# Hybrid trunk: windowed attention, state-space mixing, dilated attention and feed-forward blocks

A Trainium2 kernel in Tile, and a series of changes to it. Each change is traced through the code, then its result is given.

`run` walks a plan of weight pieces: each piece of a `Unit` is fetched on the sync queue into one of four `wraw` slots, `Seven` keeps its blocks in `w4` slots, and Scalar and Vector split every piece into float32r parts `whi` and `wlo`. TensorE forms three products per k tile, high by high, high by low and low by high, into pairs of `accs` banks, while `Seven` objects form a two-by-two block product from seven multiplications. Norms, softmax, convolution and the state-space steps are generators queued with `side` and advanced between k tiles, each `yield` asking for a wait. They draw on 29 `w4` slots of `work` and on four `aux` PSUM banks. These waits and the labels in `done`, reached through `need` and `until`, fix the order in which instructions are written, and from that order the data dependencies and slot releases follow.

## The inputs

The reference program's inputs, by name, type and shape:

~~~text
x: float32 [1, 256, 2048]
norm_mix: float32 [2, 2048]
norm_ffn: float32 [2, 2048]
w_up: float32 [2, 2048, 8192]
w_down: float32 [2, 8192, 2048]
ab_w_in: float32 [1, 2048, 6432]
ab_q_norm: float32 [1, 64]
ab_k_norm: float32 [1, 64]
ab_sinks: float32 [1, 16]
ab_conv_w: float32 [1, 4, 3072]
ab_conv_b: float32 [1, 3072]
ab_dt_bias: float32 [1, 32]
ab_a_log: float32 [1, 32]
ab_d_skip: float32 [1, 32]
ab_gate_norm: float32 [1, 2048]
ab_w_out: float32 [1, 3072, 2048]
c_w_qkv: float32 [1, 2048, 6144]
c_q_norm: float32 [1, 64]
c_k_norm: float32 [1, 64]
c_w_o: float32 [1, 2048, 2048]
~~~

## The kernel

This version passes the check below. Parts that the changes do not touch are left out, as marked.

~~~python
from contextlib import ExitStack
import concourse.bass as bass
import concourse.tile as tile
from concourse import mybir
from concourse._compat import with_exitstack
F32 = mybir.dt.float32
F32R = mybir.dt.float32r
I32 = mybir.dt.int32
AF = mybir.ActivationFunctionType
OP = mybir.AluOpType
AX = mybir.AxisListType
D = 2048
T = 256
FF = 4 * D
EPS = 1e-5
NEG = -1e30
KD = D // 128
W = 512
KC = 2
NS = D // W
AQ, AK, AV, AZ, AX0, AB, AC, ADT = 0, 1024, 1152, 1280, 3328, 5376, 5888, 6400
R_MIX, R_FFN, R_GATE, R_CB, R_QK = 0, 32, 64, 80, 104
C_ID, C_TRI, C_CB, C_M0, C_M1, C_N1 = 0, 128, 256, 384, 768, 1152
C_ALL = 1536
R_ALL = 108
RAW = 4
AHEAD = 3
FREE = 1100.0
HEAVY = 1200.0
LIMIT = 1200.0
CAP = (2, 2, 2, 3)
XZ = ((0, 0), (1, 0), (0, 1), (2, 0), (1, 1), (3, 0), (2, 1), (3, 1))
@with_exitstack
def trunk(ctx: ExitStack, tc: tile.TileContext, x, norm_mix, norm_ffn, w_up, w_down, ab_w_in, ab_q_norm,
# ... lines 35 to 37 left out
    consts = ctx.enter_context(tc.tile_pool(name="consts", bufs=1))
    wpool = ctx.enter_context(tc.tile_pool(name="weights", bufs=4))
    work = ctx.enter_context(tc.tile_pool(name="work", bufs=29))
    small = ctx.enter_context(tc.tile_pool(name="small", bufs=4))
    accs = ctx.enter_context(tc.tile_pool(name="accs", bufs=4, space=bass.MemoryType.PSUM))
    auxs = ctx.enter_context(tc.tile_pool(name="auxs", bufs=4, space=bass.MemoryType.PSUM))
    dram = ctx.enter_context(tc.tile_pool(name="dram", bufs=1, space=bass.MemoryType.DRAM))
# ... lines 45 to 47 left out
        def __init__(self, engine, name, fixed, each):
            self.engine, self.name, self.fixed, self.each = engine, name, fixed, each
        def __getattr__(self, op):
            f = getattr(self.engine, op)
            def call(out, *a, **k):
                n = 1
                for d in out.shape[1:]:
                    n *= d
                spent[self.name] += self.fixed + n * self.each * (0.5 if op == "tensor_scalar" else 1)
                return f(out, *a, **k)
            return call
    V, S, PE = Engine(nc.vector, "V", 90, 1.04), Engine(nc.scalar, "S", 240, 0.83), Engine(nc.tensor, "PE", 0, 0.84)
    def slot(name):
        return work.tile([128, 4, T], F32R, name=name, tag="w4")
    def w4(shape, name):
        return work.tile(shape, F32, name=name, tag="w4")
    def aux(name):
        return auxs.tile([128, W], F32, name=name, tag="aux")
    def f32(ap):
        return ap.bitcast(F32)
    nc.scalar.preload_act_table(AF.Exp)
    cst = consts.tile([128, C_ALL], F32, name="cst")
# ... lines 70 to 73 left out
    res = consts.tile([128, 2, D], F32, name="res")
    xt = x.rearrange("b (t p) d -> p (b t) d", p=128)
    def load_x(j):
        nc.sync.dma_start(res[:, :, j * W:(j + 1) * W], xt[:, :, j * W:(j + 1) * W])
    gains = consts.tile([128, R_ALL], F32, name="gains")
    ones = consts.tile([128, 128], F32, name="ones")
# ... lines 80 to 93 left out
    def rows(ap, n, name):
        t = consts.tile([128, n], F32, name=name)
        nc.gpsimd.dma_start(t, bass.AP(tensor=ap.tensor, offset=ap.offset, ap=[[0, 128], [1, n]]))
        return t
# ... lines 98 to 106 left out
    cwT = consts.tile([128, 96], F32, name="cwT")
    def params():
        yield 16
        p = aux("pp")
        PE.transpose(p[:, :108], par, ident[:108, :108])
        PE.transpose(p[:, 128:224], cw, ident[:96, :96])
        V.tensor_copy(gains[:, R_FFN:], p[:, R_FFN:R_ALL])
        V.tensor_copy(cwT, p[:, 128:224])
        yield 4
    tasks = []
    done = set()
    clock = [0]
    def side(gen, label=None):
        tasks.append([clock[0], gen, label])
    def step(forced=False, skip=()):
# ... lines 122 to 150 left out
    def need(label):
        while label not in done:
            assert step(True) or label in done, label
    def until(label):
        while label not in done:
            yield None
    def free(ps):
        done.add(id(ps))
    def rsqrt(v, scale, shape, name):
        a = small.tile(shape, F32, name=name + "a", tag="rs_a")
        y = small.tile(shape, F32, name=name + "y", tag="rs_y")
        t = small.tile(shape, F32, name=name + "t", tag="rs_t")
        V.tensor_scalar(a, v, scale, EPS, op0=OP.mult, op1=OP.add)
        V.tensor_scalar(t.bitcast(I32), a.bitcast(I32), 1, None, op0=OP.logical_shift_right)
        V.tensor_scalar(y.bitcast(I32), t.bitcast(I32), -1.0, float(0x5F3759DF), op0=OP.mult, op1=OP.add)
        for _ in range(3):
            V.tensor_tensor(t, y, y, op=OP.mult)
            V.scalar_tensor_tensor(t, t, -0.5, a, op0=OP.mult, op1=OP.mult)
            V.scalar_tensor_tensor(y, t, 1.5, y, op0=OP.add, op1=OP.mult)
        return y
    def split(hi, lo, src, gain=None):
        if gain is None:
            S.activation(hi, src, AF.Copy)
            V.tensor_tensor(lo, src, f32(hi), op=OP.subtract)
        else:
            S.activation(hi, src, AF.Copy, scale=gain)
            V.scalar_tensor_tensor(lo, src, gain, f32(hi), op0=OP.mult, op1=OP.subtract)
    plan = []
    class Unit:
        def __init__(self, segs, ktiles, after, flip=False, needs={}, mark=None):
            self.segs, self.ktiles, self.after, self.flip, self.needs, self.mark = segs, ktiles, after, flip, needs, mark
            self.n = sum(s[2] for s in segs)
            self.pieces = [(self, c) for c in range(0, len(ktiles), KC)]
    def unit(*a, **k):
        plan.extend(Unit(*a, **k).pieces)
    SEVEN = (("P1", "a", "11"), ("P2", "b", "21"), ("Q6", "a", "t2"), ("Q7", "c", "12"), ("Q5", "a", "11"),
             ("Q4", "c", "21"), ("Q3", "a", "22"))
    LOADS = {"P1": ("11",), "P2": ("21", "12", "22")}
    SUMS = {"Q6": ("t2", "11", "22"), "Q4": ("21", "21", "t2")}
    class Seven:
        def __init__(self, w, rows, c0, kts, operands, to, needs, mark):
            self.w, self.rows, self.c0, self.operands, self.to, self.needs, self.mark = \
                w, rows, c0, operands, to, needs, mark
            self.halves = kts // KC
            self.raw, self.bank = {}, {}
            self.pieces = [(self, (p, h)) for p in range(7) for h in range(self.halves)]
        def tile(self, b, h):
            self.raw[b, h] = t = work.tile([128, KC, W], F32, name="sraw", tag="w4")
            return t
        def fetch(self, p, h):
            for b in LOADS.get(SEVEN[p][0], ()):
                r, c = self.rows[int(b[0]) - 1] + h * KC, self.c0 + (int(b[1]) - 1) * W
                nc.sync.dma_start(self.tile(b, h),
                                  self.w[r * 128:(r + KC) * 128, c:c + W].rearrange("(k p) c -> p k c", p=128))
        def add(self, p, h):
            if SEVEN[p][0] in SUMS:
                o, x, y = SUMS[SEVEN[p][0]]
                x, y = self.raw[x, h], self.raw[y, h]
                V.tensor_tensor(self.raw[o, h] if o != "t2" else self.tile(o, h), x, y, op=OP.add)
        def accumulate(self, p, h):
            o = {"P1": ("11", 0), "P2": ("12", 1)}.get(SEVEN[p][0])
            if o is not None:
                r, c = self.rows[o[1]] + h * KC, self.c0 + W
                nc.gpsimd.dma_start(self.raw[o[0], h],
                                    self.w[r * 128:(r + KC) * 128, c:c + W].rearrange("(k p) c -> p k c", p=128),
                                    accum_op=OP.add)
        def source(self, p, h):
            return self.raw[SEVEN[p][2], h]
        def evict(self, p):
            name, b, _ = SEVEN[p]
            t, j, op = {"P1": (0, 0, OP.add), "P2": (0, 0, OP.add), "Q6": (1, 0, OP.add), "Q7": (1, 1, OP.subtract),
                        "Q5": (1, 1, OP.subtract), "Q4": (1, 0, OP.add), "Q3": (0, 1, OP.subtract)}[name]
            r = self.to[t][j]
            V.tensor_tensor(r, r, self.bank[b], op=op)
    def run():
        todo = plan
        raws, parts = {}, {}
        def fetch(i):
            if i >= len(todo):
                return
            u, c = todo[i]
            if isinstance(u, Seven):
                u.fetch(*c)
                return
            kt = u.ktiles[c][0]
            raws[i] = raw = wpool.tile([128, KC, u.n], F32, name="wraw", bufs=RAW)
            o = 0
            for w, c0, m in u.segs:
                nc.sync.dma_start(raw[:, :, o:o + m],
                                  w[kt * 128:(kt + KC) * 128, c0:c0 + m].rearrange("(k p) c -> p k c", p=128))
                o += m
        def add(i):
            if i < len(todo) and isinstance(todo[i][0], Seven):
                todo[i][0].add(*todo[i][1])
        def high(i):
            if i < len(todo):
                u, c = todo[i]
                if isinstance(u, Seven):
                    raws[i] = u.source(*c)
                raw = raws[i]
                hi = wpool.tile([128, KC, raw.shape[2]], F32R, name="whi", bufs=AHEAD + 2)
                S.activation(hi, raw, AF.Copy)
                parts[i] = [hi]
        def low(i):
            if i < len(todo):
                raw = raws.pop(i)
                lo = wpool.tile([128, KC, raw.shape[2]], F32R, name="wlo", bufs=AHEAD + 1)
                V.tensor_tensor(lo, raw, f32(parts[i][0]), op=OP.subtract)
                parts[i].append(lo)
                u, c = todo[i]
                if isinstance(u, Seven):
                    u.accumulate(*c)
        for i in range(RAW):
            if i % 2 == 0:
                load_x(i // 2)
            fetch(i)
        for i in range(AHEAD):
            high(i)
            low(i)
            if i == 0:
                need(todo[0][0].needs[0])
            if i % 2 == 0:
                load_x(2 + i // 2)
            fetch(RAW + i)
        high(AHEAD)
        pending = []
        before = ps = None
        kept, held = [], []
        for i, (u, c) in enumerate(todo):
            if i:
                low(i + AHEAD - 1)
                fetch(i + AHEAD - 1 + RAW)
                high(i + AHEAD)
                add(i + AHEAD + 1)
            if i == 4:
                nc.sync.dma_start(cst[:, C_TRI:], shapes[:, C_TRI:])
            for f in pending:
                f()
            pending = []
            hi, lo = parts.pop(i)
            if isinstance(u, Seven):
                p, h = c
                name, b, _ = SEVEN[p]
                if p in u.needs and h == 0:
                    need(u.needs[p])
                new = b not in u.bank
                if new:
                    u.bank[b] = aux("sp")
                sp = u.bank[b]
                xh, xl, t0 = u.operands(name)
                tick(True)
                for k in range(KC):
                    q = h * KC + k
                    wh, wl = xh[:, q, t0:t0 + 128], xl[:, q, t0:t0 + 128]
                    PE.matmul(sp, wh, hi[:, k], start=new and k == 0, stop=False, skip_group_check=True)
                    PE.matmul(sp, wh, lo[:, k], start=False, stop=False, skip_group_check=True)
                    PE.matmul(sp, wl, hi[:, k], start=False, stop=q == u.halves * KC - 1, skip_group_check=True)
                if h == u.halves - 1:
                    pending.append(lambda u=u, p=p: u.evict(p))
                    if p == 6:
                        done.add(u.mark)
                continue
            segs, ktiles, flip, n = u.segs, u.ktiles, u.flip, u.n
            if c == 0:
                if before is not None:
                    need(before)
                before = ps and id(ps)
                ps = [accs.tile([128, W], F32, name="acc") for _ in range(2)]
                kept.append(ps)
            if c in u.needs:
                need(u.needs[c])
            end = i == len(todo) - 1
            for k in range(KC):
                tick()
                first, last = c + k == 0, c + k == len(ktiles) - 1
                xh, xl, j = ktiles[c + k][1]()
                xh, xl = xh[:, j], xl[:, j]
                if flip:
                    for b in range(n // 128):
                        o = ps[b // 2][:, (b % 2) * T:(b % 2 + 1) * T]
                        wh, wl = hi[:, k, b * 128:(b + 1) * 128], lo[:, k, b * 128:(b + 1) * 128]
                        PE.matmul(o, wh, xh, start=first and b % 2 == 0, stop=False, skip_group_check=True)
                        PE.matmul(o, wh, xl, start=False, stop=False, skip_group_check=True)
                        PE.matmul(o, wl, xh, start=False, stop=last, skip_group_check=True)
                else:
                    rows = [(t, k, xh, xl) for t in range(2)]
                    if end:
                        held += rows
                        rows = sorted(held, key=lambda r: r[:2]) if last else []
                    for t, q, xh, xl in rows:
                        o = ps[t][:, :n]
                        h, l = xh[:, t * 128:(t + 1) * 128], xl[:, t * 128:(t + 1) * 128]
                        PE.matmul(o, h, hi[:, q], start=first, stop=False)
                        PE.matmul(o, h, lo[:, q], start=False, stop=False)
                        PE.matmul(o, l, hi[:, q], start=False, stop=last and q == k)
            if c + KC >= len(ktiles):
                pending.append(lambda u=u, ps=ps: u.after(ps))
                if u.mark is not None:
                    done.add(u.mark)
        for f in pending:
            f()
    class Norm:
        def __init__(self, row, rowwise):
            self.row, self.rowwise = row, rowwise
            self.ss = small.tile([128, 2, NS], F32, name="ss", tag="ss", bufs=2)
            self.hi, self.lo = [None] * NS, [None] * NS
        def ktiles(self):
            return [(k, lambda k=k: (self.hi[k // 4], self.lo[k // 4], k % 4)) for k in range(KD)]
        def needs(self):
            return {4 * j: ("hT", self.row, j) for j in range(NS)}
        def stripe(self, j, wait=3):
            if wait:
                yield wait
            self.hi[j], self.lo[j] = slot("hThi"), slot("hTlo")
            ps = []
            for a in range(2):
                p = aux("xT")
                for b in range(2):
                    kt = 4 * j + 2 * a + b
                    for t in range(2):
                        PE.transpose(p[:, b * T + t * 128:b * T + (t + 1) * 128],
                                     res[:, t, kt * 128:(kt + 1) * 128], ident)
                ps.append(p)
                yield 2
            for a in range(2):
                for b in range(2):
                    g = gains[:, self.row + 4 * j + 2 * a + b:self.row + 4 * j + 2 * a + b + 1]
                    S.activation(self.hi[j][:, 2 * a + b], ps[a][:, b * T:(b + 1) * T], AF.Copy, scale=g)
                for b in range(2):
                    g = gains[:, self.row + 4 * j + 2 * a + b:self.row + 4 * j + 2 * a + b + 1]
                    V.scalar_tensor_tensor(self.lo[j][:, 2 * a + b], ps[a][:, b * T:(b + 1) * T], g,
                                           f32(self.hi[j][:, 2 * a + b]), op0=OP.mult, op1=OP.subtract)
                yield 2
        def squares(self, j, wait):
            yield wait + 1
            for t in range(2):
                junk = w4([128, W], "junk")
                S.activation(junk, res[:, t, j * W:(j + 1) * W], AF.Square, accum_out=self.ss[:, t, j:j + 1])
            yield 2
        def factors(self):
            for j in range(NS):
                yield from until(("ss", self.row, j))
            s = small.tile([128, 2], F32, name="sst", tag="sst")
            V.tensor_reduce(s, self.ss, axis=AX.X, op=OP.add)
            y = rsqrt(s, 1.0 / D, [128, 2], "n")
            self.rs = consts.tile([128, 2], F32, name=f"rs{self.row}")
            V.tensor_copy(self.rs, y)
            yield 2
            if self.rowwise:
                d = small.tile([128, T], F32, name="diag", tag="diag", bufs=1)
                for t in range(2):
                    V.tensor_scalar(d[:, t * 128:(t + 1) * 128], ident, self.rs[:, t:t + 1], None, op0=OP.mult)
                yield 8
                p = aux("rsb")
                PE.matmul(p[:, :T], ones, d, start=True, stop=True)
                yield 1
                self.rsb = small.tile([128, T], F32, name="rsb", tag="rsb", bufs=2)
                V.tensor_copy(self.rsb, p[:, :T])
                yield 1
        def begin(self, j, wait=3):
            side(self.stripe(j, wait), ("hT", self.row, j))
            self.rest(j, wait)
        def rest(self, j, wait):
            side(self.squares(j, wait), ("ss", self.row, j))
            if j == NS - 1:
                side(self.factors(), ("rs", self.row))
        def rs_at(self, t):
            return self.rs[:, t:t + 1]
        def rsb2(self):
            return self.rsb[:, None, :].to_broadcast([128, 2, T])
    def head_norm(nm, ps, n, name):
        yield from until(("rs", nm.row))
        sq = w4([128, 2, n * 64], name + "sq")
        for t in range(2):
            S.activation(sq[:, t], ps[t][:, :n * 64], AF.Square, scale=nm.rs_at(t))
        yield 2
        s = small.tile([128, 2, n], F32, name=name + "s", tag="hn_s")
        V.tensor_reduce(s, sq.rearrange("p t (h e) -> p t h e", e=64), axis=AX.X, op=OP.add)
        y = rsqrt(s, 1.0 / 64, [128, 2, n], name)
        f = small.tile([128, 2, n], F32, name=name + "f", tag="hn_f")
        V.tensor_tensor(f, y, nm.rs[:, :, None].to_broadcast([128, 2, n]), op=OP.mult)
        yield 2
        return f
    def heads_T(nm, ps, gain, name, box):
        f = yield from head_norm(nm, ps, 8, name)
        qn = w4([128, 2, W], name + "n")
        for t in range(2):
            V.tensor_tensor(qn[:, t].rearrange("p (h e) -> p h e", e=64),
                            ps[t].rearrange("p (h e) -> p h e", e=64),
                            f[:, t, :, None].to_broadcast([128, 8, 64]), op=OP.mult)
        free(ps)
        yield 6
        qT = w4([128, 4, T], name + "T")
        for a in range(2):
            p = aux(name + "p")
            for b in range(2):
                for t in range(2):
                    PE.transpose(p[:, b * T + t * 128:b * T + (t + 1) * 128],
                                 qn[:, t, (2 * a + b) * 128:(2 * a + b + 1) * 128], ident)
            yield 1
            S.activation(qT[:, 2 * a:2 * a + 2], p.rearrange("p (b t) -> p b t", b=2), AF.Copy,
                         scale=gains[:, gain:gain + 1])
            yield 2
        box.append(qT)
        yield 1
    BL = ((0, 128), (128, 384))
    def pair(b, pre, first, qT, kT, vs, hi, lo, mask, mult=None, sink=None, post=None):
# ... lines 458 to 462 left out
        for h in range(2):
# ... lines 464 to 466 left out
            PE.matmul(p[:, 128:384], qT[r, b, 128:256], kT[r, :], start=True, stop=True)
            sc.append(p)
        yield 1
        sm = w4([128, 2, 384], "sm")
        m = small.tile([128, 4], F32, name="m", tag="m")
        den = small.tile([128, 4], F32, name="den", tag="den")
        nm = small.tile([128, 4], F32, name="nm", tag="nm")
        es = small.tile([128, 4], F32, name="es", tag="es")
        for h in range(2):
            for i, (c0, c1) in enumerate(BL):
                V.tensor_tensor_reduce(sm[:, h, c0:c1], sc[h][:, c0:c1], mask[:, c0:c1], 0.125,
                                       -3e38 if sink is None else sink(b, h), OP.add, OP.max,
                                       m[:, 2 * h + i:2 * h + i + 1])
        V.tensor_scalar(nm, m, -1.0, None, op0=OP.mult)
        yield 2
        for h in range(2):
            for i, (c0, c1) in enumerate(BL):
                k = 2 * h + i
                S.activation(sm[:, h, c0:c1], sm[:, h, c0:c1], AF.Exp, bias=nm[:, k:k + 1],
                             accum_out=None if mult is not None else den[:, k:k + 1])
            if sink is not None:
                S.activation(es[:, 2 * h:2 * h + 2], nm[:, 2 * h:2 * h + 2], AF.Exp, bias=sink(b, h))
# ... lines 489 to 502 left out
        yield 3
        pts = w4([128, 2, 384], "pt")
        ps = []
        for h in range(2):
            p = aux("pT")
            for i in range(3):
                PE.transpose(p[:, i * 128:(i + 1) * 128], sm[:, h, i * 128:(i + 1) * 128], ident)
            ps.append(p)
        yield 1
        for h in range(2):
# ... lines 513 to 525 left out
    def add_stripe(ps, j, last=None):
        for t in range(2):
            r = res[:, t, j * W:(j + 1) * W]
            V.tensor_tensor(r, ps[t], r, op=OP.add)
            if last is not None:
                last(t, j)
        free(ps)
    def residual_unit(w, ktiles, j, needs={}, nm=None, last=None, check=None, mark=None):
        def after(ps):
            if check is not None:
                check()
            add_stripe(ps, j, last)
            if nm is not None:
                nm.begin(j)
        return Unit([(w, j * W, W)], ktiles, after, needs=needs, mark=mark)
    def residual_units(w, ktiles, needs={}, nm=None):
        for j in range(NS):
            plan.extend(residual_unit(w, ktiles, j, needs if j == 0 else {}, nm).pieces)
    win, wout = ab_w_in[0], ab_w_out[0]
    n0 = Norm(R_MIX, True)
    for j in range(NS):
        side(n0.stripe(j, (0, 1, 4, 8)[j]), ("hT", n0.row, j))
    for j in range(NS):
        n0.rest(j, 9 + 2 * j)
    side(params(), "params")
    mixh, mixl = [None] * 6, [None] * 6
    v0 = consts.tile([128, 2, 2, 64], F32, name="v0")
    k0T = consts.tile([128, 2, T], F32, name="k0T")
    dt = consts.tile([128, 2, 32], F32, name="dt")
    cum = consts.tile([128, 2, 32], F32, name="cum")
    ecum = consts.tile([128, 32], F32, name="ecum")
    dtd = consts.tile([128, 32], F32, name="dtd")
    dth = consts.tile([128, 2, 32], F32, name="dth")
    dsh = consts.tile([128, 32], F32, name="dsh")
    rsh = consts.tile([128, 2], F32, name="rsh")
    cumd = dram.tile([32, 2, 128], F32, name="cumd")
    btok = consts.tile([128, 4, 128], F32, name="btok")
    dtx = small.tile([128, 2, 32], F32, name="dtx", bufs=1)
    def keys0(ps):
        yield from until(("rs", n0.row))
        for t in range(2):
            S.activation(v0[:, t], ps[t][:, 128:256].rearrange("p (h e) -> p h e", e=64), AF.Copy,
                         scale=n0.rs_at(t))
        f = yield from head_norm(n0, ps, 2, "k")
        kn = w4([128, 2, 2, 2, 64], "kn")
        for t in range(2):
            V.tensor_tensor(kn[:, t],
                            ps[t][:, 0:128].rearrange("p (h e) -> p h e", e=64)[:, :, None, :]
                            .to_broadcast([128, 2, 2, 64]),
                            f[:, t, :, None, None].to_broadcast([128, 2, 2, 64]), op=OP.mult)
        yield from until("dtx")
        free(ps)
        yield 4
        p = aux("kTp")
        for h in range(2):
            for t in range(2):
                PE.transpose(p[:, h * T + t * 128:h * T + (t + 1) * 128],
                             kn[:, t, h].rearrange("p d e -> p (d e)"), ident)
        yield from until("params")
        V.tensor_scalar(k0T, p.rearrange("p (h t) -> p h t", h=2), gains[:, R_QK + 1:R_QK + 2], None, op0=OP.mult)
        yield 2
    def steps(ps):
        st = [128, 2, 32]
        yield from until(("rs", n0.row))
        V.tensor_scalar(rsh, n0.rs, 0.5, None, op0=OP.mult)
        for t in range(2):
            V.scalar_tensor_tensor(dtx[:, t], ps[t][:, 256:288], n0.rs_at(t), dtb, op0=OP.mult, op1=OP.add)
        done.add("dtx")
        e = small.tile(st, F32, name="sp_e", bufs=1)
        z = small.tile(st, F32, name="sp_z", bufs=1)
        q = small.tile(st, F32, name="sp_q", bufs=1)
        V.tensor_scalar(e, dtx, -1.0, None, op0=OP.mult)
        V.tensor_tensor(e, e, dtx, op=OP.min)
        S.activation(e, e, AF.Exp)
        yield 4
        V.tensor_scalar(z, e, 2.0, None, op0=OP.add)
        V.reciprocal(z, z)
        V.tensor_tensor(z, z, e, op=OP.mult)
        V.tensor_tensor(e, z, z, op=OP.mult)
        V.tensor_scalar(q, e, 1.0 / 17, 1.0 / 15, op0=OP.mult, op1=OP.add)
        yield 2
        for i, c in enumerate((13, 11, 9, 7, 5, 3, 1)):
            V.tensor_tensor(q, q, e, op=OP.mult)
            V.tensor_scalar(q, q, 1.0 / c, None, op0=OP.add)
            if i == 3:
                yield 4
        V.scalar_tensor_tensor(q, q, 2.0, z, op0=OP.mult, op1=OP.mult)
        V.scalar_tensor_tensor(dt, dtx, 0.0, q, op0=OP.max, op1=OP.add)
        a = small.tile([128, 32], F32, name="aexp", bufs=1)
        S.activation(a, alog, AF.Exp)
        yield 1
        da = small.tile(st, F32, name="da", bufs=1)
        V.tensor_scalar(a, a, -1.0, None, op0=OP.mult)
        V.tensor_tensor(da, dt, a[:, None, :].to_broadcast(st), op=OP.mult)
        V.tensor_scalar(dth, dt, 0.5, None, op0=OP.mult)
        V.tensor_scalar(dsh, dskip, 0.5, None, op0=OP.mult)
        yield 9
        p = aux("cump")
        d2 = da.rearrange("p c h -> p (c h)")
        PE.matmul(p[:, 0:64], tri, d2, start=True, stop=True)
        PE.matmul(p[:, 64:128], ones, d2, start=True, stop=True)
        V.tensor_copy(cum, p[:, 0:64].rearrange("p (c h) -> p c h", c=2))
        V.tensor_tensor(dtd, p[:, 64:96], cum[:, 0], op=OP.subtract)
        pr = aux("cumr")
        for c in range(2):
            PE.matmul(pr[0:32, c * 128:(c + 1) * 128], da[:, c], tri, start=True, stop=True)
        cr = small.tile([32, 2, 128], F32, name="cumrow", bufs=1)
        V.tensor_copy(cr, pr[0:32, 0:T].rearrange("p (c t) -> p c t", c=2))
        nc.scalar.dma_start(cumd, cr)
        S.activation(ecum, cum[:, 1], AF.Exp)
        S.activation(dtd, dtd, AF.Exp)
        yield 2
        V.tensor_scalar(ecum, ecum, 0.25, None, op0=OP.mult)
        yield 2
    def after_kvd(ps):
        side(keys0(ps), "k0T")
        side(steps(ps), "steps")
    def swa(u, ps):
        box = []
        side(heads_T(n0, ps, R_QK, "q", box), ("q0T", u))
        def alloc():
            mixh[u], mixl[u] = slot("mixh"), slot("mixl")
            return
            yield 2
        side(alloc())
        for b in range(4):
            side(pair(b, ("q0T", u), ("swa", u, b - 2) if b > 1 else None, lambda: box[0], lambda b: k0T[:, u], lambda t, h: v0[:, t, u],
                                   lambda: mixh[u], lambda: mixl[u], mask0,
                                   sink=lambda b, h: sinks[:, 8 * u + 2 * b + h:8 * u + 2 * b + h + 1]),
                 ("swa", u, b))
        def finish():
            for b in range(4):
                yield from until(("swa", u, b))
        side(finish(), ("mix", u))
    unit([(win, AK, 256), (win, ADT, 32)], n0.ktiles(), after_kvd, needs=n0.needs())
    unit([(win, AQ, W)], n0.ktiles(), lambda ps: swa(0, ps))
    unit([(win, AQ + W, W)], n0.ktiles(), lambda ps: swa(1, ps))
    def conv(ps, ch, y):
        pre = w4([128, 4, T], "pre")
        for a in range(2):
            V.tensor_tensor(pre[:, 2 * a:2 * a + 2], ps[a].rearrange("p (b t) -> p b t", b=2), n0.rsb2(), op=OP.mult)
        free(ps)
        yield 2
        for b in range(4):
            c = ch + b
            S.activation(y[:, b], pre[:, b], AF.Identity, scale=cwT[:, 72 + c:73 + c],
                         bias=gains[:, R_CB + c:R_CB + c + 1])
        yield 4
        for b in range(4):
            c = ch + b
            for k in (1, 2, 3):
                o = 24 * (3 - k) + c
                V.scalar_tensor_tensor(y[:, b, k:], pre[:, b, :T - k], cwT[:, o:o + 1], y[:, b, k:],
                                       op0=OP.mult, op1=OP.add)
            yield 1
        yield 1
        th = w4([128, 4, T], "th")
        S.activation(th, y, AF.Tanh, scale=0.5)
        yield 1
        V.scalar_tensor_tensor(y, th, 1.0, y, op0=OP.add, op1=OP.mult)
        yield 5
    bc = {}
    def conv_b(ps):
        bc["B"] = BT = w4([128, 4, T], "BT")
        yield from conv(ps, 16, BT)
        p = aux("btp")
        for g in range(4):
            PE.transpose(p[:, g * 128:(g + 1) * 128], BT[:, g, 0:128], ident)
        yield 1
        V.tensor_copy(btok, p.rearrange("p (g n) -> p g n", g=4))
        yield 2
    def conv_c(ps):
        bc["C"] = CT = w4([128, 4, T], "CT")
        yield from conv(ps, 20, CT)
    unit([(win, AB, W)], n0.ktiles(), lambda ps: side(conv_b(ps), "B"), flip=True)
    unit([(win, AC, W)], n0.ktiles(), lambda ps: side(conv_c(ps), "C"), flip=True)
    dxs, wts = {}, {}
    def decays(g):
        yield from until("steps")
        wt = []
        for c in range(2):
            w = w4([128, 8, 128], "wt")
            nc.scalar.dma_start(w, bass.AP(tensor=cumd.tensor, offset=cumd.offset + g * 8 * T + c * 128,
                                           ap=[[0, 128], [T, 8], [1, 128]]))
            wt.append(w)
        yield from until("B")
        yield from until("C")
        p = aux("cbp")
        cb = small.tile([128, 2, 128], F32, name="cb", tag="cb", bufs=2)
# ... lines 715 to 776 left out
    def gate(g, ps):
# ... lines 778 to 791 left out
        s = small.tile([128, 2], F32, name="gs", tag="gs")
# ... lines 793 to 815 left out
    def after_x(g, ps):
        side(ssd(g, ps), ("y", g))
        side(decays(g), ("wt", g))
# ... lines 819 to 826 left out
    NB = FF // W
    NC = NB // 2
    def mlp(layer, nm, nxt, last=None):
# ... lines 830 to 848 left out
        def operands(c):
            for k in marks[c - 1] if 0 < c < NC - 2 else [("up", layer)] if c else []:
                yield from until(k)
            if c == NC - 1:
                yield from until(("uf", layer, 2 * c + 1))
            for i in (2 * c, 2 * c + 1):
# ... lines 855 to 858 left out
                yield 2
            if c == NC - 1:
                return
            a1, a2 = uf[2 * c], uf[2 * c + 1]
            s1, s2 = w4([128, 4, T], "s1"), w4([128, 4, T], "s2")
            o, n = slice(0, 128), slice(128, T)
            V.tensor_tensor(s1[:, :, o], a2[:, :, n], a1[:, :, n], op=OP.subtract)
# ... lines 866 to 873 left out
        def after_up(i, ps):
            side(squared(i, ps), ("uf", layer, i))
            if i % 2:
                side(operands(i // 2), ("sums", layer, i // 2))
        def up(i):
            return Unit([(wu, i * W, W)], nm.ktiles(), lambda ps: after_up(i, ps),
                        needs=nm.needs() if i == 0 else {}, mark=("up", layer) if i == NB - 1 else None).pieces
        marks = {c: [] for c in range(NC)}
        def down(c, j):
            kts = [(4 * (2 * c + b) + k, (lambda b=b, k=k: u[2 * c + b] + (k,))) for b in range(2) for k in range(4)]
            marks[c].append(("down", layer, c, j))
            if c < NC - 1:
                return residual_unit(wd, kts, j, {4 * b: ("u", layer, 2 * c + b) for b in range(2)},
                                     mark=marks[c][-1]).pieces
            def whole():
                assert all(("down", layer, k, j) in done or ("down", layer, k, j - j % 2) in done for k in range(NC - 1))
            return residual_unit(wd, kts, j, {4 * b: ("u", layer, 2 * c + b) for b in range(2)}, nxt, last, whole).pieces
        def seven(c, j):
            def parts(name):
                i, k, t = {"P1": (0, 0, 0), "P2": (0, 1, 0), "Q4": (0, 1, 128), "Q5": (1, 0, 0), "Q6": (1, 0, 128),
                           "Q7": (1, 1, 0), "Q3": (1, 1, 128)}[name]
                return (sums[c][k] if i else u[2 * c + k]) + (t,)
            marks[c].append(("down", layer, c, j))
            return Seven(wd, (8 * c, 8 * c + 4), j * W, 4, parts,
                         [[res[:, t, (j + i) * W:(j + i + 1) * W] for i in range(2)] for t in range(2)],
                         {0: ("u", layer, 2 * c), 1: ("u", layer, 2 * c + 1), 2: ("sums", layer, c)},
                         marks[c][-1]).pieces
        def mixed(rest, s, start, end):
            n, k = len(s), 0
            for i, x in enumerate(rest):
                while k < n and i >= start + (end - start) / n * k:
                    plan.append(s[k])
                    k += 1
                plan.append(x)
            plan.extend(s[k:])
        ups = sum((up(i) for i in range(NB)), [])
        plan.extend(ups[:16])
        o = 16
        for c, n in enumerate((20, 20, 8, 20, 20, 24, 0)):
            x, o = ups[o:o + n], o + n
            if c == NC - 2:
                x = sum((down(c, j) for j in (0, 1)), []) + sum((down(c + 1, j) for j in range(NS)), [])
                mixed(x, seven(c, 2), 2, 19)
            elif n == 8:
                mixed(x + down(c, 2) + down(c, 3), seven(c, 0), 4.5, 16)
            else:
                mixed(x, seven(c, 0) + seven(c, 2), 4.5, n + (3 if n == 24 else 0))
    n2 = Norm(R_MIX + 16, False)
    mlp(0, n1, n2)
    wqkv = c_w_qkv[0]
    oh, ol = [None] * 4, [None] * 4
    def dilated(g):
        boxes = [[], []]
        vb = []
        def after_qk(i, ps):
            side(heads_T(n2, ps, R_QK + 2 + i, "qk"[i], boxes[i]), ("qk", g, i))
            if i == 1:
                def alloc():
                    oh[g], ol[g] = slot("oh"), slot("ol")
                    return
                    yield 2
                side(alloc())
                for b in range(4):
                    side(pair(b, ("qk", g, 1), ("dil", g, b - CAP[g]) if b >= CAP[g] else None, lambda: boxes[0][0], lambda b: boxes[1][0][:, b],
                              lambda t, h: vb[0][:, t, h * 64:(h + 1) * 64],
                              lambda: oh[g], lambda: ol[g], mask1, mult=mult1, post=("v", g)), ("dil", g, b))
                def finish():
                    for b in range(4):
                        yield from until(("dil", g, b))
                side(finish(), ("o", g))
        def values(ps):
            v = w4([128, 2, W], "v")
            vb.append(v)
            for t in range(2):
                S.activation(v[:, t], ps[t], AF.Copy, scale=n2.rs_at(t))
            free(ps)
            yield 2
        def qk():
            for i in range(2):
                unit([(wqkv, i * D + g * W, W)], n2.ktiles(), lambda ps, i=i: after_qk(i, ps),
                     needs=n2.needs() if g == 0 and i == 0 else {})
        def v():
            unit([(wqkv, 2 * D + g * W, W)], n2.ktiles(), lambda ps: side(values(ps), ("v", g)))
        return qk, v
    parts = [dilated(g) for g in range(4)]
    for g, i in ((0, 0), (0, 1), (1, 0), (1, 1), (2, 0), (3, 0), (2, 1), (3, 1)):
        parts[g][i]()
    n3 = Norm(R_FFN + 16, False)
    residual_units(c_w_o[0], [(i, (lambda i=i: (oh[i // 4], ol[i // 4], i % 4))) for i in range(16)],
                   {4 * g: ("o", g) for g in range(4)}, n3)
    ot = out.rearrange("b (t p) d -> p (b t) d", p=128)
    def store(t, j):
        nc.scalar.dma_start(ot[:, t, j * W:(j + 1) * W], res[:, t, j * W:(j + 1) * W])
    mlp(1, n3, None, last=store)
    run()
_INS = ['x', 'norm_mix', 'norm_ffn', 'w_up', 'w_down', 'ab_w_in', 'ab_q_norm', 'ab_k_norm', 'ab_sinks', 'ab_conv_w',
        'ab_conv_b', 'ab_dt_bias', 'ab_a_log', 'ab_d_skip', 'ab_gate_norm', 'ab_w_out', 'c_w_qkv', 'c_q_norm',
        'c_k_norm', 'c_w_o']
_OUTS = [((1, 256, 2048), 'float32')]
def _shapes():
# ... lines 974 to 977 left out
    c[:, C_ID:C_ID + 128] = np.eye(128)
    c[:, C_TRI:C_TRI + 128] = low
    c[:, C_CB:C_CB + 128] = 0.25 * low
    own = i[:, None] - i[None, :]
# ... lines 982 to 984 left out
    n = np.where(dist >= 0, (dist <= 128) + (dist % 4 == 0) * 1 + (dist % 16 == 0) * 1, 0)
    c[:, C_M1:C_M1 + 384] = np.where(n > 0, 0, NEG)
    c[:, C_N1:C_N1 + 384] = n
    return c
def kernel(**inputs):
# ... lines 990 to 996 left out
    for name in _INS + ['shapes']:
        a = _shapes() if name == 'shapes' else _np.ascontiguousarray(inputs[name])
        arrays[f"in_{name}_dram"] = a
        args.append(nc.dram_tensor(f"in_{name}_dram", a.shape, _mybir.dt.from_np(a.dtype), kind="ExternalInput").ap())
    for i, (shape, dtype) in enumerate(_OUTS):
        dt = _mybir.dt.from_np(_np.dtype(dtype))
        args.append(nc.dram_tensor(f"out_{i}_dram", shape, dt, kind="ExternalOutput").ap())
# ... lines 1004 to 1009 left out
~~~

## The check

Each version is built for the chip and then run in the instruction-level simulator with its race detector on. The run must end, and the outputs must be finite and agree with the reference within bounds. A version can fail by a data race (a PSUM bank conflict among them), a semaphore race, a deadlock, NaN or inf, wrong values, a read of memory that it has not written, or a refusal by the build. The simulator fills memory that was never written with NaN and refuses most reads of bytes that still belong to an earlier tile. Tile gives a tile its slot at its first write; tiles of one tag take their slots in the order in which the code first writes them, while other ready work may be reordered; a deadlock over slots is found when the kernel is built.

## Change 1, to the kernel above

~~~diff
--- before.py
+++ after.py
@@ -273,6 +273,7 @@
                 load_x(2 + i // 2)
             fetch(RAW + i)
         high(AHEAD)
+        nc.sync.dma_start(cst[:, C_TRI:], shapes[:, C_TRI:])
         pending = []
         before = ps = None
         kept, held = [], []
@@ -282,8 +283,6 @@
                 fetch(i + AHEAD - 1 + RAW)
                 high(i + AHEAD)
                 add(i + AHEAD + 1)
-            if i == 4:
-                nc.sync.dma_start(cst[:, C_TRI:], shapes[:, C_TRI:])
             for f in pending:
                 f()
             pending = []
@@ -544,9 +543,7 @@
     win, wout = ab_w_in[0], ab_w_out[0]
     n0 = Norm(R_MIX, True)
     for j in range(NS):
-        side(n0.stripe(j, (0, 1, 4, 8)[j]), ("hT", n0.row, j))
-    for j in range(NS):
-        n0.rest(j, 9 + 2 * j)
+        n0.begin(j, (0, 1, 4, 8)[j])
     side(params(), "params")
     mixh, mixl = [None] * 6, [None] * 6
     v0 = consts.tile([128, 2, 2, 64], F32, name="v0")
@@ -640,6 +637,7 @@
     def after_kvd(ps):
         side(keys0(ps), "k0T")
         side(steps(ps), "steps")
+    unit([(win, AK, 256), (win, ADT, 32)], n0.ktiles(), after_kvd, needs=n0.needs())
     def swa(u, ps):
         box = []
         side(heads_T(n0, ps, R_QK, "q", box), ("q0T", u))
@@ -657,9 +655,8 @@
             for b in range(4):
                 yield from until(("swa", u, b))
         side(finish(), ("mix", u))
-    unit([(win, AK, 256), (win, ADT, 32)], n0.ktiles(), after_kvd, needs=n0.needs())
-    unit([(win, AQ, W)], n0.ktiles(), lambda ps: swa(0, ps))
-    unit([(win, AQ + W, W)], n0.ktiles(), lambda ps: swa(1, ps))
+    for u in range(2):
+        unit([(win, AQ + u * W, W)], n0.ktiles(), lambda ps, u=u: swa(u, ps))
     def conv(ps, ch, y):
         pre = w4([128, 4, T], "pre")
         for a in range(2):
~~~

The change issues the `cst[:, C_TRI:]` load before the main loop, queues the first norm's stripes and squares through `n0.begin`, and places the `after_kvd` unit ahead of a loop over the two `swa` units. Two things are to be checked: whether each `squares` read of `res` follows the `load_x` that fills its stripe, and whether the `w4` tiles' new first-write order leaves every slot obtainable.

`load_x(0)` and `load_x(1)` are issued in the first loop of `run`, before `need(todo[0][0].needs[0])` steps any task. `load_x(2)` and `load_x(3)` follow that `need`, ahead of the main loop. `stripe` yields a nonzero `wait` and `squares` yields `wait + 1`: 1, 2, 5 and 9 against 0, 1, 4 and 8 for the stripes, which are queued in front, read the same columns of `res` and keep their waits. Each `squares` is due one wait behind its stripe's first transposes, so behind the same `load_x`.

A stripe first-writes `hThi` and `hTlo`, a `squares` two `junk` tiles: 8 + 8 = 16 of 29 slots. The next users of `w4`, `keys0` and `heads_T`, wait for `("rs", n0.row)`, which `factors` completes after all four `ss` labels. Any order among the sixteen finds a free slot. The `aux` banks stay obtainable too: `("rs", n0.row)` is now due at 9 + 2 + 12 = 23, so `steps` takes `cump` and `cumr` 20 waits later, at 43, and reads both in the same stretch, while the pairs of `swa(0, ps)` start only at 32 + 17 = 49.

The plan still holds the `after_kvd` unit, then `swa` 0 and 1, with `u=u` binding each index. The `cst[:, C_TRI:]` load is issued before the main loop, and `steps` is queued only after eight pieces.

Verdict: it passes the check.

Result: the version passed the check.

## Change 2, to the kernel above

~~~diff
--- before.py
+++ after.py
@@ -640,6 +640,7 @@
     def after_kvd(ps):
         side(keys0(ps), "k0T")
         side(steps(ps), "steps")
+    unit([(win, AK, 256), (win, ADT, 32)], n0.ktiles(), after_kvd, needs=n0.needs())
     def swa(u, ps):
         box = []
         side(heads_T(n0, ps, R_QK, "q", box), ("q0T", u))
~~~

The change adds a `unit` call for the `AK` and `ADT` columns with `after_kvd` before `swa`, while the existing identical call stays. Two things are to be checked: whether each `ps` pair is freed only after both `keys0` and `steps` have read it, given the shared `"dtx"` label, and whether every reader of `k0T`, `v0`, `dt` and `cum` sees complete, correct values.

The first `steps` sets `"dtx"` for both `keys0` tasks. The second `steps` reads `ps[t][:, 256:288]` in its first stretch, while its `keys0` has two `yield 2` of `head_norm` before `free(ps)`, so the reads come first. Both units multiply the same columns of `win`, so `k0T`, `v0`, `dt` and `cum` are written twice with equal values.

`sp_e` has `bufs=1`. `("rs", n0.row)` takes 16 + 2 waits of the last `squares` and 12 of `factors`: 30. The first `steps` then writes `e` and parks at `yield 4`; its last read of `e` lies beyond yields of 4, 2 and 4. The second unit ends after 32 k steps, so the second `steps` writes its own `e` in that gap.

That write needs the one slot, held until the first task's reads of `e`. Those reads stand behind it on Vector, whose queue the Trainium skill's PSUM page calls strict FIFO. The subtraction in `low` is stuck there too, so four `wraw` slots stay held and the next `fetch` waits. Nothing can move.

Verdict: it deadlocks.

Result: the version deadlocked.

~~~text
DeadlockException: Deadlock detected!
Tile wraw_663 (needed by I-664, InstDMACopy from kernel.py::239) is waiting for a slot of tag 'wraw' (without tag= or offset=, a tile's tag is its name) of pool 'weights' (bufs=4); all of that tag's slots are held by wraw_535, wraw_553, wraw_573, wraw_598.
Tile sp_e_649 (needed by I-652, InstTensorScalarPtr from kernel.py::57) is waiting for a slot of tag 'sp_e' (without tag= or offset=, a tile's tag is its name) of pool 'small' (bufs=1); all of that tag's slots are held by sp_e_627.
If the tiles on a line above must be live at the same time, raise bufs= for their tag or give some of them another tag.
  line 1005, in kernel: with _tile.TileContext(nc) as tc:
~~~

## Change 3, to the kernel above

~~~diff
--- before.py
+++ after.py
@@ -544,9 +544,7 @@
     win, wout = ab_w_in[0], ab_w_out[0]
     n0 = Norm(R_MIX, True)
     for j in range(NS):
-        side(n0.stripe(j, (0, 1, 4, 8)[j]), ("hT", n0.row, j))
-    for j in range(NS):
-        n0.rest(j, 9 + 2 * j)
+        n0.begin(j, (0, 1, 4, 8)[j])
     side(params(), "params")
     mixh, mixl = [None] * 6, [None] * 6
     v0 = consts.tile([128, 2, 2, 64], F32, name="v0")
~~~

The change replaces the two loops that queue the first norm's stripes and then its squares with one loop over `n0.begin`, so each `squares` task follows its stripe and takes that stripe's wait. Two things are to be checked: whether each `squares` read of `res` follows the `load_x` of that stripe, and whether the first-write order of `junk`, `hThi` and `hTlo` leaves every `w4` slot obtainable.

In `run`, `load_x(0)` and `load_x(1)` precede `need(todo[0][0].needs[0])`, where tasks first step; `load_x(2)` and `load_x(3)` come after it, still before the main loop. `begin` queues `stripe(j, wait)` and then `squares(j, wait)`, which yields `wait + 1`. With `wait` of 0, 1, 4 and 8, the squares are due at 1, 2, 5 and 9. The stripe reads the same 512 columns of `res`, is queued first, is due one earlier and keeps its wait. The `Square` activations of stripe j therefore follow its `load_x` as the transposes do.

Four stripes take one `hThi` and one `hTlo` each, and four `squares` take two `junk` tiles each. That is 16 first writes against `bufs=29`, so none has to wait for a release, in whatever order they come. `keys0` and `heads_T`, which write `w4` next, stand behind `("rs", n0.row)`, and `factors` completes it only after `("ss", 0, 0)` to `("ss", 0, 3)`.

An earlier `factors` does not overtake `cst`: the copy is issued at `i == 4`, and `steps` is queued at piece 8. Nor does it crowd the four `aux` banks: `("rs", n0.row)` is due at 9 + 2 + 12 = 23, so `steps` takes `cump` and `cumr` 20 waits later, at 43, and reads both in the same stretch, while the pairs of `swa(0, ps)` start only at 32 + 17 = 49.

Verdict: it passes the check.

Result: the version passed the check.
